# A change to a kernel

A Trainium2 kernel in raw Bass. Each change is traced through the code before it is run; then its result is given, and at the end why.

## The inputs

From the reference program:

~~~python
D_MODEL = 1024
BATCH = 1
SEQ = 512
DEPTH = 1
DEC_BATCH = 8
DEC_SEQ = 1
PAST_LEN = 2048
PAGE_SIZE = 128
MIX_WIDTH = D_MODEL
HEAD_DIM = 64
ATTN_WIDTH = MIX_WIDTH // 2
N_Q_HEADS = ATTN_WIDTH // HEAD_DIM
N_KV_HEADS = 2
GQA_GROUP = N_Q_HEADS // N_KV_HEADS
KV_WIDTH = N_KV_HEADS * HEAD_DIM
WINDOW = 128
GM_WIDTH = MIX_WIDTH - ATTN_WIDTH
GM_GROUPS = 4
GM_DIM = GM_WIDTH // GM_GROUPS
CHUNK = 128
D_FF = 2816
PLE_DIM = 256
IN_COLS = ATTN_WIDTH + 2 * KV_WIDTH + 2 * GM_WIDTH
SPLITS = (ATTN_WIDTH, ATTN_WIDTH + KV_WIDTH, ATTN_WIDTH + 2 * KV_WIDTH,
          ATTN_WIDTH + 2 * KV_WIDTH + GM_WIDTH)
RMS_EPS = 1e-6
LN_EPS = 1e-5
ATTN_SCALE = HEAD_DIM ** -0.5
kernel_name = "hymba_swa_sink_gmlp_macaron_step"
_drawn_inputs = setup_inputs
def setup_inputs(seed: int = 0) -> dict:
    key = jax.random.key(seed)
    ks = iter(jax.random.split(key, 40))
    f32 = jnp.float32
    L, D, F = DEPTH, D_MODEL, D_FF
    def nrm(shape, scale):
        return jax.random.normal(next(ks), shape, f32) * scale
    def gain(shape):
        return 1.0 + nrm(shape, 0.05)
    return {
        "x_prompt": nrm((BATCH, SEQ, D), 1.0),
        "x_sample": nrm((DEC_BATCH, DEC_SEQ, D), 1.0),
        "cache_k_win": nrm((L, DEC_BATCH, WINDOW, N_KV_HEADS, HEAD_DIM), 1.0),
        "cache_v_win": nrm((L, DEC_BATCH, WINDOW, N_KV_HEADS, HEAD_DIM), 1.0),
        "p_prompt": nrm((L, BATCH, SEQ, PLE_DIM), 1.0),
        "p_sample": nrm((L, DEC_BATCH, DEC_SEQ, PLE_DIM), 1.0),
        "g_ffn1": gain((L, D)),
        "w1_ffn1": nrm((L, D, F), D ** -0.5),
        "w3_ffn1": nrm((L, D, F), D ** -0.5),
        "w2_ffn1": nrm((L, F, D), F ** -0.5),
        "g_mix": gain((L, D)),
        "w_in": nrm((L, D, IN_COLS), D ** -0.5),
        "b_in": nrm((L, IN_COLS), 0.02),
        "attn_sinks": nrm((L, N_Q_HEADS), 0.5),
        "gm_ln_g": gain((L, GM_WIDTH)),
        "gm_ln_b": nrm((L, GM_WIDTH), 0.02),
        "gm_w_s": nrm((L, GM_GROUPS, CHUNK, CHUNK), CHUNK ** -0.5),
        "gm_b_s": 1.0 + nrm((L, GM_GROUPS, CHUNK), 0.1),
        "w_out": nrm((L, MIX_WIDTH, D), MIX_WIDTH ** -0.5),
        "b_out": nrm((L, D), 0.02),
        "g_ffn2": gain((L, D)),
        "w1_ffn2": nrm((L, D, F), D ** -0.5),
        "w3_ffn2": nrm((L, D, F), D ** -0.5),
        "w2_ffn2": nrm((L, F, D), F ** -0.5),
        "g_ple": gain((L, D)),
        "w_ple_gate": nrm((L, D, D), D ** -0.5),
        "w_ple_proj": nrm((L, PLE_DIM, D), PLE_DIM ** -0.5),
        "g_final": gain((D,)),
    }
def setup_inputs(seed=0):
    import zlib
    import numpy as np
    out = dict(_drawn_inputs(seed))
    spreads = {}
    factors = {'attn_sinks': 8.0, 'gm_ln_b': 2.855, 'b_out': 3.337, 'g_ffn2': 3.458, 'g_ple': 169.957}
    for name, (base, spread) in spreads.items():
        noise = np.random.default_rng([zlib.crc32(name.encode()), seed]).standard_normal(out[name].shape)
        drawn = base * np.exp(spread * noise) if base else spread * noise
        out[name] = __import__('jax').numpy.asarray(drawn.astype(out[name].dtype))
    for name, factor in factors.items():
        out[name] = (out[name] * factor).astype(out[name].dtype)
    return out
~~~

## The kernel

This version passes the check below. Parts that the changes do not touch are left out, as marked.

~~~python
import collections
from contextlib import ExitStack
import concourse.bass as bass
from concourse import mybir
F32 = mybir.dt.float32
F32R = mybir.dt.float32r
I32 = mybir.dt.int32
ALU = mybir.AluOpType
ACT = mybir.ActivationFunctionType
AX_X = mybir.AxisListType.X
P = 128
D, FF, PLE = 1024, 2816, 256
TP, TS = 512, 8
T = TP + TS
HALF = T // 2
NB = TP // P
KD, KF, KP = D // P, FF // P, PLE // P
HD, NQ, NKV, GQ = 64, 8, 2, 4
GM, GG = 512, 4
W = 128
# ... lines 21 to 32 left out
LAST_HALVES = tuple((m, h) for h in range(2) for m in range(N_WHOLE, KD))
ITEM_UNIT = (3, 4, 5, 6, 7, 8, 9, 10)
C_BOUT, C_Q, C_K, C_V, C_U, C_G, C_FIN, C_LNG, C_LNB, N_COLS = 32, 40, 44, 45, 46, 50, 54, 62, 66, 70
# ... lines 36 to 43 stand in the diff
X_DIRECT = (0, 1, 4, 5, 6, 7)
X_BY_DVE = (2, 3)
X_BY_ACT = (0, 1, 7, 4, 5, 6)
# ... lines 47 to 51 left out
CHUNKS = ((0, 1), (9, 10))
DN_CHUNKS = ((2, 3, 4, 5), (6, 7, 8))
H_SLOT = (2, 3, 0, 1, 2, 3, 0, 1, 2, 3, 0)
UNITS = ()
for pair_ in range(2, KF // 2):
    UNITS += (("up", pair_, 0),)
    for chunk_, pairs_ in enumerate(DN_CHUNKS):
        if pair_ == pairs_[-1] + 1:
            UNITS += tuple(("dn", chunk_, i) for i in range(KD // 2))
    UNITS += (("up", pair_, 1),)
# ... lines 62 to 68 stand in the diff
UNIT_STEPS = ("w_sum13", "w_hi_a", "w_sum24", "w_hi_13", "w_lo_a", "w_hi_24", "w_lo_13", "w_hi_22", "w_lo_24",
              "w_lo_22")
def ffn_loads():
# ... lines 72 to 84 stand in the diff
        if kind == "up":
            return [("w", "up", n) for n in arg[0]]
        return [("w", "down", arg[0], m) for m in arg[1]]
# ... lines 88 to 98 left out
    at = {}
    def put(n, place, *what):
# ... lines 101 to 108 stand in the diff
        put(n + 1, "d", ("h", p))
        if p not in DN_PAIRS:
            put(n + 1, "e", ("h_hi", p), ("h_lo", p))
        else:
            put(n + 1, "e", ("h_hi", p), ("h_sum", p), ("hs_hi", p))
            if any(p == pairs[-1] for pairs in DN_CHUNKS):
                put(n + 1, "f", ("h_lo", p), ("hs_lo", p))
            else:
                put(n + 2, "b", ("h_lo", p))
                put(n + 2, "c", ("hs_lo", p))
    def finish(n):
        kind, p, i = UNITS[n]
        if kind == "dn":
# ... lines 122 to 128 stand in the diff
                steps += side[n]
        elif kind == "unit":
            n, = arg
# ... lines 132 to 137 stand in the diff
            steps.append(("prod", n, 1))
            if behind:
                steps.append(("comb", n - 1))
            steps += at.get((n, "a"), []) + q[0]
            steps += [("prod", n, 5), ("seed", n)] + q[1] + at.get((n, "b"), [])
            if behind:
                steps.append(("prod", n - 1, 4))
            steps += [("snap", n, 5)] + q[2] + at.get((n, "c"), []) + [("prod", n, 6)]
            if behind:
                steps += finish(n - 1)
            steps += at.get((n, "d"), []) + q[3] + [("prod", n, 2), ("snap", n, 6)] + at.get((n, "e"), []) + q[4]
            if is_dn:
                steps.append(("dn_b", n))
            steps.append(("prod", n, 3))
# ... lines 152 to 157 stand in the diff
            q = [ahead[a:b] for a, b in zip([0] + cut, cut)]
# ... lines 159 to 177 stand in the diff
        return [("in", u) for u in range(N_IN)]
    return [("gate", 0), ("proj", 0), ("proj", 1)] + [("gate", m) for m in range(1, KD)]
def weight_plan(steps):
    done, count = {}, 0
    for s in range(2):
        for kind, *arg in steps:
# ... lines 184 to 195 left out
        for key in (last_keys(0) + [("out", m) for m in range(KD)] if s == 0 else last_keys(1)):
            count += 1
            done[key] = count
    used, arrived = [0] * 14, collections.Counter()
    cell, slot, free, raw, index = {}, {}, {}, {}, {}
    def tile(key, s_, parts=1):
        c = SLOT_CELL[s_]
        slot[key], cell[key] = s_, c
        free[key] = max(used[c], used[c + 1])
        used[c] = used[c + 1] = done[key]
        arrived[s_] += 16 * parts
        raw[key] = arrived[s_]
        index[key] = len(index)
    for s in range(2):
        half = s
        for kind, *arg in ffn_loads():
            if kind == "unit":
                j, = arg
                g = N_UNIT * s + j
                key = ("unit", s, j)
                b = 7 * half
                cell[key], slot[key] = b, half
                for r, (name, *_) in PRODUCT.items():
                    free[(name, s, j)] = used[b + CELL[name]]
                    used[b + CELL[name]] = done[("prod", s, j, r)]
                for name, lane, parts in (("a11", 3 * half, 1), ("a12", 6 + half, 1),
# ... lines 222 to 227 stand in the diff
                    order = (1, 2, 0) if s == 1 and kind == "up" and arg[0][0] == 0 else (0, 1, 2)
                    tile(key, 3 * half + order[r])
            half = 1 - half
        if s == 0:
            n = 0
            for key in last_keys(0) + [("out", m) for m in range(KD)]:
                q = key[0] == "in" and IN_ORDER[key[1]][0] == "q"
                tile(key, MIX_SLOTS[n % 4], NKV if q else 3 if key[0] == "out" else 1)
# ... lines 236 to 240 left out
def mixer_steps():
# ... lines 242 to 272 left out
    def put(u, k, *stages):
        extra[(u, k)] = list(stages) + extra.get((u, k), [])
# ... lines 275 to 288 left out
    steps = []
# ... lines 290 to 299 left out
def hybrid_decoder_layer(nc, a, o):
    steps = mixer_steps()
    ffn = ffn_steps()
    done, cell, slot, free, raw, index = weight_plan(ffn)
    with ExitStack() as ctx:
        def sb(name, shape, dt=F32, scope=ctx):
            return scope.enter_context(nc.sbuf_tensor(name, shape, dt))
        def skip(scope, nbytes, name):
            sb(name, [P, nbytes // 4], scope=scope)
        def sem(name):
            return ctx.enter_context(nc.semaphore(name))
# ... lines 311 to 332 left out
        with ExitStack() as s:
            wh = sb("w_hi", [P, 14, 512], F32R, s)
            with ExitStack() as under:
                w_raw = sb("w_raw", [P, 14, 512], scope=under)
            wl = sb("w_lo", [P, 14, 512], F32R, s)
# ... lines 338 to 342 left out
            with ExitStack() as under:
                skip(under, 4 * Q * 4, "skip_t4")
                h_hi = sb("h_hi", [P, KD, T], F32R, under)
                h_lo = sb("h_lo", [P, KD, T], F32R, under)
            hop_hi = sb("hop_hi", [P, 4, 7, Q], F32R, s)
            with ExitStack() as under:
                hop = sb("hop", [P, 4, 7, Q], scope=under)
            hop_lo = sb("hop_lo", [P, 4, 7, Q], F32R, s)
# ... lines 351 to 419 left out
        raw_in = [sem(f"raw_in{i}") for i in range(10)]
        w_hi_ready, w_lo_ready = sem("w_hi_ready"), sem("w_lo_ready")
        unit_done = sem("unit_done")
# ... lines 423 to 434 left out
        sq_added = sem("sq_added")
        stat_summed, root_ready = sem("stat_summed"), sem("root_ready")
        stat_spread, rstd_ready = sem("stat_spread"), sem("rstd_ready")
# ... lines 438 to 449 stand in the diff
        mix_in = sem("mix_in")
        cache_in, ws_in = sem("cache_in"), sem("ws_in")
# ... lines 452 to 487 left out
        def pair(i, width=HALF):
            return ps[:, 2 * i:2 * i + 2, 0:width]
# ... lines 490 to 492 left out
            return ap.rearrange("p (h t) -> p h t", h=2)
        def col(c):
# ... lines 495 to 501 stand in the diff
        def w_cells(t, s, n, name, count=1):
            c = cell[("unit", s, n)] + CELL[name]
            return t[:, c:c + count, 0:k_tiles(n) * P]
        def w_second(s, n, i):
            width = k_tiles(n) * P
            return w_a2[:, (N_UNIT * s + n) % 2, i * width:(i + 1) * width].unsqueeze(1)
        def w_part(s, n, k_half, m):
# ... lines 509 to 512 left out
            k0, k1 = 2 * DN_CHUNKS[p][0], 2 * DN_CHUNKS[p][-1] + 2
# ... lines 514 to 519 left out
        def slot_read(s, p):
            before = [q for q in range(p) if H_SLOT[q] == H_SLOT[p]]
            if not before:
                return done[("up", s, N_STD - 1)]
            if before[-1] in CHUNKS[0]:
                return done[("down", s, 0, KD - 1)]
            c = next(c for c in range(len(DN_CHUNKS)) if before[-1] in DN_CHUNKS[c])
            return done[("prod", s, UNIT_OF[("dn", c, KD // 2 - 1)], 4)]
        def h_rows(p):
            return (2, T4 + 1, T4 - B22) if p in DN_PAIRS else (2, 4, 1)
        t4 = tt[:, 0:2, :].rearrange("p a (h t) -> p (a h) t", h=2)
        def flat(ap):
            return ap.rearrange("p a t -> p (a t)")
        def banks(first, step):
            return ps[:, first:first + step + 1:step, 0:HALF]
# ... lines 535 to 550 stand in the diff
            elif key in down_index:
# ... lines 552 to 557 stand in the diff
                eng.wait_ge(gate_lo, late_gates.index(key) + 1)
            else:
                i = summed.index(key)
                eng.wait_ge(lo_in[i % 2], 16 * (i // 2 + 1))
        def std_key(s, arg):
            kind, *rest = arg
            if kind == "next":
                return last_keys(s)[rest[0]]
            return (kind, s, *rest)
        w_dram = {n: a[n][0].rearrange("(k p) c -> p k c", p=P)
# ... lines 568 to 570 left out
        down_names = ("w2_ffn1", "w2_ffn2")
# ... lines 572 to 575 left out
        def _(sp_):
            def slot_free(key):
                if free[key]:
                    sp_.wait_ge(unit_done, free[key])
            def load(key, src):
                slot_free(key)
                kn = src.shape[1]
                dst = w_at(w_raw, key).rearrange("p (k c) -> p k c", k=kn)
                sp_.dma_start(dst, src).then_inc(raw_in[slot[key]], 16)
            def load_unit(s, n):
                g = N_UNIT * s + n
                kn = k_tiles(n)
                if g >= 2:
                    sp_.wait_ge(w_summed, 4 * (g - 2) + 2)
                    sp_.wait_ge(unit_hi, 4 * (g - 1))
                if UNITS[n][0] == "up":
                    _, p, i = UNITS[n]
                    c0 = (2 * p + 1) * P
                    sp_.dma_start(w_a2[:, g % 2, :].rearrange("p (k c) -> p k c", k=KD),
                                  w_dram[up_names[s][i]][:, :, c0:c0 + P]).then_inc(raw_in[8 + g % 2], 16)
                else:
                    for r in range(2):
                        sp_.dma_start(w_second(s, n, r).rearrange("p o (k c) -> p (o k) c", k=kn), w_part(s, n, r, 1)
                                      ).then_inc(raw_in[8 + g % 2], 16)
                for r, name in enumerate(("a11", "a12")):
                    slot_free((name, s, n))
                    lane = 6 + slot[("unit", s, n)] if r else 3 * slot[("unit", s, n)]
                    sp_.dma_start(w_cells(w_raw, s, n, name).rearrange("p o (k c) -> p (o k) c", k=kn),
                                  w_part(s, n, r, 0)).then_inc(raw_in[lane], 16)
            def load_ffn(s, first=0):
                for kind, *arg in ffn_loads():
                    if kind == "unit":
                        load_unit(s, arg[0])
                    elif kind == "up":
# ... lines 610 to 615 stand in the diff
                        for m in ms:
                            load(("down", s, c, m), w_dram[down_names[s]][:, k0:k1, m * P:(m + 1) * P])
            for h, landed in enumerate((x_in, x_in_right)):
                for b in range(NB):
                    part = slice(h * 512, (h + 1) * 512)
                    sp_.dma_start(x_rows[:, b, part], a["x_prompt"][0, b * P:(b + 1) * P, part]).then_inc(landed[b], 16)
# ... lines 622 to 625 left out
            for name in ("g_mix", "g_ffn2", "g_ple", "b_out"):
                sp_.dma_start(rows[r0:r0 + 8, :], a[name][0].rearrange("(k p) -> k p", p=P)).then_inc(rows_in, 16)
# ... lines 628 to 632 left out
            sp_.dma_start(rows[C_K:C_FIN, :], b_in[512:1792].rearrange("(k p) -> k p", p=P)).then_inc(rows_in, 16)
            sp_.dma_start(rows[C_FIN:C_LNG, :], a["g_final"].rearrange("(k p) -> k p", p=P)).then_inc(rows_in, 16)
            for r0, name in ((C_LNG, "gm_ln_g"), (C_LNB, "gm_ln_b")):
                sp_.dma_start(rows[r0:r0 + GG, :], a[name][0].rearrange("(k p) -> k p", p=P)).then_inc(rows_in, 16)
            load_ffn(0, 2)
            offset = {"q": 0, "k": 512, "v": 640, "u": 768, "g": 1280}
            for u, name in enumerate(IN_ORDER):
                key = ("in", u)
                c0 = offset[name[0]] + (int(name[1]) * P if name[0] in "ug" else 0)
                if name[0] == "q":
                    j = int(name[1])
                    slot_free(key)
                    for c in range(NKV):
                        src = w_dram["w_in"][:, :, c * 256 + j * HD:c * 256 + (j + 1) * HD]
                        dst = w_at(w_raw, key).rearrange("p (k c d) -> p k c d", k=KD, c=NKV)[:, :, c, :]
# ... lines 648 to 651 left out
            for m in range(KD):
                key = ("out", m)
                slot_free(key)
                dst = w_at(w_raw, key).rearrange("p (k c) -> p k c", k=KD)
# ... lines 656 to 673 left out
            for b in (2, 3):
                sp_.wait_ge(y_ready[b], 2)
                sp_.dma_start(o["y_prompt"][0, b * P:(b + 1) * P, :], y[:, b, :]).then_inc(out_done, 16)
            sp_.wait_ge(y_ready[NB], 2)
            sp_.dma_start(o["y_sample"].rearrange("b t d -> (b t) d"), y[0:TS, NB, :]).then_inc(out_done, 16)
            sp_.wait_ge(y_ready[0], 2)
            sp_.dma_start(o["y_prompt"][0, 0:P, :], y[:, 0, :]).then_inc(out_done, 16)
            sp_.wait_ge(out_done, 16 * 13)
        @block.scalar
        def _(act):
            def split_hi(key):
                act.wait_ge(raw_in[slot[key]], raw[key])
                nc.scalar.activation(w_at(wh, key), w_at(w_raw, key), ACT.Copy).then_inc(w_hi_ready, 1)
                if key in summed:
                    act.wait_ge(w_hi_ready, index[key] + 1)
# ... lines 689 to 698 stand in the diff
                nc.scalar.activation(rstd[:, 0:TP], ps[:, 6, :], ACT.Copy).then_inc(rstd_ready, 1)
# ... lines 700 to 707 stand in the diff
                            pass
                        else:
                            act.wait_ge(h_ready, 13 * s + f)
                        act.wait_ge(a_ready, 4 * s + f + 1)
                        nc.scalar.activation(tb, ta, ACT.Silu).then_inc(silu_ready, 1)
                    elif kind == "up" and arg[0] == 1:
                        spread(2 * s)
                    elif kind == "xo_hi":
# ... lines 716 to 719 left out
                        else:
                            act.wait_ge(xo_summed, 4 * s + 1 + (T1, T3, T2, T4).index(op))
                        nc.scalar.activation(xo_at(xo_hi, op), xo_at(xo_raw, op),
                                             ACT.Copy).then_inc(xo_hi_ready, 1)
                    elif kind == "w_hi_a":
                        j, = arg
                        half = slot[("unit", s, j)]
                        act.wait_ge(raw_in[3 * half], raw[("a11", s, j)])
# ... lines 728 to 750 left out
                    elif kind == "seed":
                        j, = arg
                        b = 3 * (j % 2)
                        act.wait_ge(unit_done, done[("prod", s, j, 1)])
                        nc.scalar.activation(ps[:, b + 1, 0:Q], ps[:, b, 0:Q], ACT.Copy).then_inc(seeded, 1)
                    elif kind == "snap":
# ... lines 757 to 759 left out
                        act.wait_ge(unit_done, done[("prod", s, j, r)])
                        if g:
                            act.wait_ge(combined, g)
                        nc.scalar.activation(snap[:, 0 if r == 5 else 1, :], ps[:, b + 2 if r == 5 else b, 0:Q], ACT.Copy,
                                             scale=1.0 if UNITS[j][0] == "up" else 0.5).then_inc(snapped, 1)
                    elif kind == "silu":
                        j, = arg
                        g = N_UNIT * s + j
                        p = UNITS[j][1]
                        b = 3 * (j % 2)
                        act.wait_ge(combined, g + 1)
                        nc.scalar.activation(t4[:, 2:4, :], t4[:, 2:4, :], ACT.Silu)
                        act.wait_ge(unit_done, done[("prod", s, j, 4)])
                        act.wait_ge(h_ready, 13 * s + 4 + p - 2)
# ... lines 774 to 780 stand in the diff
                                             ACT.Copy).then_inc(h_hi_ready, 1)
                    elif kind == "hs_hi":
                        p, = arg
                        act.wait_ge(h_summed, 3 * (len(DN_PAIRS) * s + p - 1))
                        act.wait_ge(unit_done, slot_read(s, p))
                        nc.scalar.activation(flat(hop_hi[:, H_SLOT[p], 3:7, :]), flat(hop[:, H_SLOT[p], 3:7, :]),
                                             ACT.Copy).then_inc(hs_hi_ready, 1)
                    elif kind == "x_add" and arg[0]:
                        x_hi(2 * s + 1, arg[1])
                    elif kind == "p_split" and s:
                        act.wait_ge(p_ready, KP)
                        nc.scalar.activation(p_hi[:], p_t[:], ACT.Copy).then_inc(pple_hi, 1)
# ... lines 793 to 853 left out
            for kind, *arg in steps:
# ... lines 855 to 870 left out
                elif kind == "evac":
# ... lines 872 to 882 left out
                    else:
                        dst = {"q": q_t[:, j, :], "k": k_t[:], "v": v_t[:]}[name[0]]
# ... lines 885 to 1095 left out
        def _(dve):
# ... lines 1097 to 1114 left out
            def stat_rsqrt(stat):
                if stat:
                    dve.wait_ge(stat_summed, stat)
# ... lines 1118 to 1127 left out
            def x_lo(stat, m):
                dve.wait_ge(xg_hi_ready, 8 * stat + m + 1)
                nc.vector.scalar_tensor_tensor(out=xg[stat][1][:, m, :], in0=x[:, m, :], scalar=col(8 * stat + m),
                                               in1=xg[stat][0][:, m, :].bitcast(F32),
                                               op0=ALU.mult, op1=ALU.subtract).then_inc(xg_lo_ready, 1)
            def take_turned(dst, p):
                nc.vector.tensor_copy(dst[:, 0:TP], ps[:, 2 * p, :])
                return nc.vector.tensor_copy(dst[:, TP:T], ps[:, 2 * p + 1, 0:TS])
            def ffn_stage(s):
# ... lines 1137 to 1147 stand in the diff
                        if f == 0:
                            dve.wait_ge(rstd_ready, 2 * (2 * s + 1))
                        else:
                            dve.wait_ge(silu_ready, 13 * s + f)
                        dve.wait_ge(unit_done, done[("up", s, 2 * f)])
                        nc.vector.tensor_tensor(halves(ta), pair(STD_PAIR[2 * f]), halves(rstd[:]),
                                                ALU.mult).then_inc(a_ready, 1)
                    elif kind == "swi_b":
# ... lines 1156 to 1159 left out
                        dve.wait_ge(unit_done, done[("up", s, 2 * f + 1)])
                        nc.vector.tensor_tensor(halves(tq), pair(STD_PAIR[2 * f + 1]), halves(rstd[:]),
                                                ALU.mult).then_inc(ab_ready, 1)
                        dve.wait_ge(silu_ready, 13 * s + f + 1)
# ... lines 1164 to 1239 left out
                    elif kind == "comb":
# ... lines 1241 to 1245 left out
                        if kind_ == "up":
                            dve.wait_ge(snapped, 2 * g + 2)
                            if i == 0:
                                dve.wait_ge(h_ready, 13 * s + 4 + p - 2)
                                dst = t4[:, 2:4, :]
                            else:
                                dve.wait_ge(unit_done, slot_read(s, p))
                                dst = hop[:, H_SLOT[p], slice(*h_rows(p)), :]
# ... lines 1254 to 1269 left out
                    elif kind == "dn_a":
# ... lines 1271 to 1273 left out
                        dve.wait_ge(unit_done, done[("prod", s, j, 3)])
# ... lines 1275 to 1277 left out
                    elif kind == "dn_d":
# ... lines 1279 to 1281 left out
                        dve.wait_ge(unit_done, done[("prod", s, j, 4)])
                        nc.vector.scalar_tensor_tensor(out=x[:, m, 0:Q], in0=ps[:, 3 * (j % 2), 0:Q], scalar=0.5,
                                                       in1=x[:, m, 0:Q], op0=ALU.mult, op1=ALU.add).then_inc(x_added, 1)
                    elif kind == "h":
                        p, = arg
                        j = UNIT_OF[("up", p, 1)]
                        g = N_UNIT * s + j
# ... lines 1289 to 1296 stand in the diff
                    elif kind == "h_sum":
                        p, = arg
                        h = hop[:, H_SLOT[p]]
                        before = 3 * (len(DN_PAIRS) * s + p - 2)
                        dve.wait_ge(h_ready, 13 * s + 4 + p - 1)
                        nc.vector.tensor_tensor(h[:, T1:T3 + 1, :], h[:, T4:T4 + 1, :].broadcast_to([P, 2, Q]),
                                                h[:, B11:B22 + 1, :], ALU.subtract).then_inc(h_summed, 1)
                        dve.wait_ge(h_summed, before + 1)
                        nc.vector.tensor_tensor(h[:, T2, :], h[:, B22, :], h[:, T1, :], ALU.subtract).then_inc(h_summed, 1)
                        dve.wait_ge(h_summed, before + 2)
# ... lines 1307 to 1313 stand in the diff
                        nc.vector.tensor_tensor(flat(hop_lo[:, H_SLOT[p], 0:n, :]), flat(hop[:, H_SLOT[p], 0:n, :]),
                                                flat(hop_hi[:, H_SLOT[p], 0:n, :]).bitcast(F32),
                                                ALU.subtract).then_inc(h_lo_ready, 1)
                    elif kind == "hs_lo":
                        p, = arg
                        dve.wait_ge(hs_hi_ready, len(DN_PAIRS) * s + p - 1)
                        nc.vector.tensor_tensor(flat(hop_lo[:, H_SLOT[p], 3:7, :]), flat(hop[:, H_SLOT[p], 3:7, :]),
                                                flat(hop_hi[:, H_SLOT[p], 3:7, :]).bitcast(F32),
                                                ALU.subtract).then_inc(hs_lo_ready, 1)
                    elif kind == "x_add":
                        c, m = arg
                        dve.wait_ge(unit_done, done[("down", s, c, m)])
                        if c:
                            dve.wait_ge(x_added, N_ADDED * (s + 1))
# ... lines 1328 to 1340 stand in the diff
                dve.wait_ge(x_turned, m + 1)
                nc.vector.tensor_copy(x[:, m, 0:TP], ps[:, X_BANK[m], :]).then_inc(x_by_dve, 1)
            def first_x_lo(m):
# ... lines 1344 to 1348 left out
                nc.vector.scalar_tensor_tensor(out=h_lo[:, m, 0:TP], in0=src, scalar=col(m),
                                               in1=h_hi[:, m, 0:TP].bitcast(F32), op0=ALU.mult,
                                               op1=ALU.subtract).then_inc(xg_lo_ready, 1)
# ... lines 1352 to 1357 left out
            def first_lo(n):
                key = first_up[n]
                dve.wait_ge(w_hi_ready, index[key] + 1)
# ... lines 1361 to 1400 left out
            for kind, *arg in steps:
# ... lines 1402 to 1433 left out
                elif kind == "soft":
                    i = arg[0]
                    j, bp, c0 = i // 2, i % 2, 16 * (i % 2)
                    dst = probs[:, bp]
# ... lines 1438 to 1457 left out
                elif kind == "p_scale":
# ... lines 1459 to 1464 left out
                    for r in range(2):
                        for c in range(NKV):
                            item = probs[:, i % 2, c, r, 0:keys(i % 2, r)]
                            at = c0 + 12 + 2 * c + r
# ... lines 1469 to 1680 left out
        def _(pe):
# ... lines 1682 to 1700 left out
            def stat_sum(stat):
                pe.wait_ge(sq_added, 9 * stat)
                for b in range(NB):
                    turn(ps[:, 6, b * P:(b + 1) * P], ssq[:, b * P:(b + 1) * P])
                pe.transpose(ps[0:TS, 7, P:2 * P], ssq[:, TP:T], ident[:]).then_inc(stat_summed, 1)
            def stat_out(stat):
                pe.wait_ge(root_ready, stat + 1)
                for b in range(NB):
                    turn(ps[:, 6, b * P:(b + 1) * P], rs[:, b:b + 1].broadcast_to([P, P]))
                turn(ps[:, 7, 8:8 + TS], rs[0:TS, NB:NB + 1].broadcast_to([TS, P]), TS).then_inc(stat_spread, 1)
# ... lines 1711 to 1716 left out
            def product(s, n, r):
# ... lines 1718 to 1725 left out
                if n == 0:
                    pe.wait_ge(xo_lo_ready, 7 * s + XO_ORDER.index(op) + 1)
                if r == 1:
# ... lines 1729 to 1735 stand in the diff
                            pe.wait_ge(x_added, N_ADDED * s + KD + KD // 2 * p + i_ + 1)
                        elif i_:
                            pe.wait_ge(h_ready, 13 * s + 4 + p - 1)
                        else:
                            pe.wait_ge(silu_ready, 13 * s + 4 + p - 1)
                elif r == 5 and n >= 2:
                    pe.wait_ge(combined, N_UNIT * s + n - 1)
# ... lines 1743 to 1748 left out
                elif r == 4:
                    pe.wait_ge(combined, g + 1)
                kn = k_tiles(n)
                cc = cell[("unit", s, n)] + CELL[name]
                for k in range(kn):
                    if kind == "up":
                        hi = xo_hi[:, op, k, :]
                        lo = xo_t4_lo[:, k, :] if op == T4 else xo_lo[:, op, k, :]
                    else:
                        p = DN_CHUNKS[c][k]
                        hi, lo = hop_hi[:, H_SLOT[p], op, :], hop_lo[:, H_SLOT[p], op, :]
                        if i == 0 and op < T1:
                            pe.wait_ge(h_lo_ready, 11 * s + p + 1)
                        elif i == 0:
                            pe.wait_ge(hs_lo_ready, len(DN_PAIRS) * s + p - 1)
                    for t, (w, m_) in enumerate(((wh, hi), (wh, lo), (wl, hi))):
                        ins = pe.matmul(ps[:, b, 0:Q], w[:, cc, k * P:(k + 1) * P], m_,
                                        start=(first and k == 0 and t == 0), stop=(k == kn - 1 and t == 2),
# ... lines 1767 to 1773 stand in the diff
                    if c:
                        if m == 0:
                            pe.wait_ge(x_added, N_ADDED * (s + 1))
                        elif m == 1:
                            pe.wait_ge(silu_ready, 13 * s + 13)
                        elif m == 2:
                            pe.wait_ge(combined, g0 + N_UNIT)
                        else:
                            pe.wait_ge(x_ready, 16 * s + (1, 2, 3, 5, 6)[m - 3])
# ... lines 1783 to 1790 stand in the diff
                for k in {None: range(kn), 0: range(2), 1: range(2, kn)}[part]:
# ... lines 1792 to 1798 stand in the diff
                            ins = pe.matmul(ps[:, bank + step * h, 0:HALF], w[:, cc, k % 4 * P:(k % 4 + 1) * P],
                                            m_[:, H_SLOT[p], row, :], start=(k == 0 and n == 0),
                                            stop=(k == kn - 1 and n == 2))
                if part != 0:
                    ins.then_inc(unit_done, 1)
            def first_stat_out():
# ... lines 1805 to 1807 left out
            def ffn_stage(s, vectors=None):
                src = xg[2 * s]
                for kind, *arg in ffn:
                    if kind == "up":
                        n, = arg
                        ready, between = None, []
                        if n < 3:
                            if s:
                                pe.wait_ge(x_ready, 8 + 6 + n)
# ... lines 1817 to 1827 stand in the diff
                            pe.wait_ge(rstd_ready, 2 * (2 * s + 1))
                        elif n == 4:
                            pe.wait_ge(a_ready, 4 * s + 1)
                        elif n == 5:
                            pe.wait_ge(ab_ready, 4 * s + 1)
                        elif n == 6:
                            pe.wait_ge(a_ready, 4 * s + 2)
# ... lines 1835 to 1879 left out
            for kind, *arg in steps:
# ... lines 1881 to 1953 left out
                elif kind == "scores":
# ... lines 1955 to 1966 left out
                    for c in range(NKV):
                        part = slice(c * HD, (c + 1) * HD)
                        for r in range(2):
                            b = 2 * bp + r
                            k0 = max(b - 1, 0) * W
# ... lines 1972 to 2156 left out
~~~

## The check

Each version is built for the chip and then run in the instruction-level simulator with its race detector on. The run must end, and the outputs must be finite and agree with the reference within bounds. A version can fail by a data race, a semaphore race, a deadlock, NaN or inf, wrong values, a read of memory that it has not written, or a refusal by the build. The simulator fills memory that was never written with NaN and refuses most reads of bytes that still belong to an earlier tile.

## Change 1, to the kernel above

~~~diff
--- before.py
+++ after.py
@@ -36,8 +36,8 @@
 Q = HALF
 N_IN = 14
 SLOT_CELL = (1, 3, 5, 8, 10, 12)
-MIX_SLOTS = (3, 2, 0, 1)
-LAST_SLOTS = (5, 0, 1, 2, 3, 4)
+MIX_SLOTS = (3, 0, 2, 1)
+LAST_SLOTS = (3, 0, 1, 2, 5, 4)
 CELL = {"a22": 0, "a11": 1, "a12": 2, "s1": 3, "s3": 4, "s2": 5, "s4": 6}
 B21, B11, B22, T1, T3, T2, T4 = range(7)
 X_BANK = (2, 3, 4, 5, 6, 4, 5, 7)
@@ -62,7 +62,9 @@
 UNIT_OF = {unit_: n for n, unit_ in enumerate(UNITS)}
 DN_PAIRS = tuple(p for pairs_ in DN_CHUNKS for p in pairs_)
 GROUPS = ((0, 1), (2, 3, 4), (5, 6, 7))
-LAST_GROUPS = ((0, 1, 2), (3, 4, 5), (6, 7))
+LAST_LOADS = ((0, 1), (2, 3), (4, 5), (6,), (7,))
+LAST_CELL = (1, 5, 3, 0, 0)
+LAST_LOAD = (0, 0, 1, 1, 2, 2, 3, 4)
 N_STD = 8
 N_UNIT = len(UNITS)
 N_ADDED = KD + KD // 2 * len(DN_CHUNKS)
@@ -72,13 +74,11 @@
     loads = [("up", (0, 1, 2)), ("up", (3, 4, 5)), ("up", (6, 7)), ("unit", 0)]
     loads += [("down", 0, ms) for ms in GROUPS]
     loads += [("unit", n) for n in range(1, N_UNIT)]
-    return loads + [("down", 1, ms) for ms in LAST_GROUPS]
+    return loads + [("last",)]
 def ffn_steps():
     loads = ffn_loads()
     steps = []
     def prep(i):
-        if i >= len(loads):
-            return [("w", "next", r) for r in range(3)]
         kind, *arg = loads[i]
         if kind == "unit":
             return [(name, arg[0]) for name in UNIT_STEPS]
@@ -101,8 +101,9 @@
         at[(n, place)] = at.get((n, place), []) + list(what)
     put(0, "b", ("h_hi", 0), ("xo_lo", 6))
     put(0, "c", ("swi_b", 3))
-    put(0, "d", ("h_lo", 0), ("h_hi", 1))
-    put(0, "e", ("h_lo", 1))
+    put(0, "d", ("h_lo", 0))
+    put(0, "e", ("h_hi", 1))
+    put(0, "f", ("h_lo", 1))
     for n, (kind, p, i) in enumerate(UNITS):
         if kind == "dn" or i == 0 or n == N_UNIT - 1:
             continue
@@ -122,7 +123,7 @@
             return [("dn_d", n)]
         return [] if i else [("silu", n)]
     for l, (kind, *arg) in enumerate(loads):
-        ahead = prep(l + 1)
+        ahead = prep(l + 1) if kind != "last" and loads[l + 1][0] != "last" else []
         if kind == "up":
             for n in arg[0]:
                 steps.append(("up", n))
@@ -132,6 +133,9 @@
             is_dn = UNITS[n][0] == "dn"
             if loads[l + 1][0] == "unit":
                 q = [ahead[0:1], ahead[1:3], ahead[3:5], ahead[5:7], ahead[7:10]]
+            elif loads[l + 1][0] == "last":
+                q = [[], [("hi", "last", 0)], [("hi", "last", 1), ("lo", "last", 0)],
+                     [("hi", "last", 2), ("lo", "last", 1)], [("lo", "last", 2)]]
             else:
                 q = [[], ahead[0:1], ahead[1:2], ahead[2:3], []]
             behind = loads[l - 1][0] == "unit"
@@ -152,6 +156,17 @@
             if is_dn:
                 steps.append(("dn_a", n))
             steps += at.get((n, "f"), []) + [("prod", n, 7)]
+        elif kind == "last":
+            n, p = N_UNIT - 1, KF // 2 - 1
+            steps += [("down_a", 0), ("comb", n), ("h_right",), ("h_right_hi",), ("h_right_lo",), ("prod", n, 4)]
+            steps += [("down_a", 1), ("h", p), ("h_hi", p), ("down_a", 2), ("h_lo", p)]
+            between = {2: [("hi", "last", 3)], 3: [("lo", "last", 3), ("hi", "last", 4)], 4: [("lo", "last", 4)],
+                       5: [("lo", "next", 0)]}
+            behind = {4: [("hi", "next", 0), ("p_turn", 0)], 5: [("hi", "next", 1), ("p_turn", 1)],
+                      6: [("lo", "next", 1), ("p_split",), ("hi", "next", 2)], 7: [("p_split_lo",), ("lo", "next", 2)]}
+            for m in range(KD):
+                steps += [("down_b" if m < 3 else "down", *(() if m < 3 else (1,)), m), ("x_add", 1, m)]
+                steps += between.get(m, []) + [("x_lo", m)] + behind.get(m, [])
         else:
             c, ms = arg
             cut = [len(ahead) * (r + 1) // len(ms) for r in range(len(ms))]
@@ -159,19 +174,9 @@
             if c == 0 and ms[0] == 0:
                 steps += [("down", 0, 0), ("comb", 0), ("prod", 0, 4)] + q[0] + [("silu", 0), ("x_add", 0, 0)]
                 steps += [("down", 0, 1)] + q[1] + [("x_add", 0, 1)]
-            elif ms[0] == 0:
-                n, p = N_UNIT - 1, KF // 2 - 1
-                steps += [("down_a", 0), ("comb", n)] + ahead[:1] + [("prod", n, 4), ("down_a", 1)]
-                steps += [("h", p), ("h_hi", p), ("down_a", 2), ("h_lo", p)] + ahead[1:]
-                for m in ms:
-                    steps += [("down_b", m), ("x_add", 1, m)]
             else:
                 for r, m in enumerate(ms):
                     steps += [("down", c, m)] + q[r] + [("x_add", c, m)]
-                    if c == 1 and m in (4, 5):
-                        steps.append(("p_turn", m - 4))
-                    elif c == 1 and m == 6:
-                        steps.append(("p_split",))
     return steps
 def last_keys(s):
     if s == 0:
@@ -222,6 +227,18 @@
                                           ("a2", 8 + g % 2, 2 if UNITS[j][0] == "dn" else 1)):
                     arrived[lane] += 16 * parts
                     raw[(name, s, j)] = arrived[lane]
+            elif kind == "last":
+                for j, ms in enumerate(LAST_LOADS):
+                    key = ("last", s, j)
+                    there = half if j < 4 else 1 - half
+                    c = 7 * there + LAST_CELL[j]
+                    lane = SLOT_CELL.index(c) if c in SLOT_CELL else 6 + there
+                    slot[key], cell[key] = lane, c
+                    free[key] = max(used[c:c + len(ms)])
+                    used[c:c + len(ms)] = [done[("down", s, 1, ms[-1])]] * len(ms)
+                    arrived[lane] += 16 * len(ms)
+                    raw[key] = arrived[lane]
+                    index[key] = len(index)
             else:
                 for r, t in enumerate(arg[-1]):
                     key = ("up", s, t) if kind == "up" else ("down", s, arg[0], t)
@@ -438,12 +455,14 @@
         dve_step = sem("dve_step")
         a_ready, silu_ready, ab_ready = sem("a_ready"), sem("silu_ready"), sem("ab_ready")
         h_ready, h_hi_ready, h_lo_ready = sem("h_ready"), sem("h_hi_ready"), sem("h_lo_ready")
+        h_right_made, h_right_hi, h_right_lo = sem("h_right_made"), sem("h_right_hi"), sem("h_right_lo")
         h_summed, hs_hi_ready, hs_lo_ready = sem("h_summed"), sem("hs_hi_ready"), sem("hs_lo_ready")
         w_summed, unit_hi, unit_lo = sem("w_summed"), sem("unit_hi"), sem("unit_lo")
         a22_negated, lo22_in = sem("a22_negated"), [sem(f"lo22_in{i}") for i in range(2)]
         seeded, snapped, combined = sem("seeded"), sem("snapped"), sem("combined")
         kept_added, x_added = sem("kept_added"), sem("x_added")
         w_negated, down_lo, out_lo = sem("w_negated"), sem("down_lo"), sem("out_lo")
+        next_lo = sem("next_lo")
         lo_in = [sem(f"lo_in{i}") for i in range(2)]
         xn_made, xo_summed = sem("xn_made"), sem("xo_summed")
         xo_hi_ready, xo_lo_ready = sem("xo_hi_ready"), sem("xo_lo_ready")
@@ -495,7 +514,11 @@
             return cols[:, c:c + 1]
         def w_at(t, key):
             c = cell[key]
-            width = 2 * len(CHUNKS[key[2]]) * P if key[0] == "down" else KD * P
+            width = KD * P
+            if key[0] == "down":
+                width = 2 * len(CHUNKS[key[2]]) * P
+            elif key[0] == "last":
+                width = len(LAST_LOADS[key[2]]) * 2 * len(CHUNKS[1]) * P
             return t[:, c:c + 2, :].rearrange("p a c -> p (a c)")[:, 0:width]
         def k_tiles(n):
             return KD // 2 if UNITS[n][0] == "up" else len(DN_CHUNKS[UNITS[n][1]])
@@ -535,16 +558,18 @@
         def down_banks(c, m):
             if c:
                 return LAST_DOWN_BANKS[m]
-            return ((6, 1), (3, 1))[m % 2]
-        down_index = {key: i for i, key in enumerate(key for key in index if key[0] == "down")}
+            return ((3, 1), (6, 1))[m % 2]
+        down_index = {key: i for i, key in enumerate(key for key in index if key[0] in ("down", "last"))}
         summed = [("up", 0, n) for n in range(4, N_STD)] + [("up", 1, n) for n in range(3, N_STD)]
         first_out = [("in", u) for u in range(8, N_IN)] + [("out", m) for m in range(3)]
         low_steps = [("gemm", u - 2, 7) for u in range(8, N_IN)] + [("gemm", 12, 7), ("gemm", 13, 2), ("out", 0, 4)]
         late_gates = [("gate", m) for m in range(4, KD)]
         first_up = [("up", 0, n) for n in range(4)]
-        by_pool = {key: i for i, key in enumerate(key for key in index if key[0] != "down" and key not in summed
-                                                  and key not in first_out and key not in late_gates
-                                                  and key not in first_up)}
+        next_first = last_keys(0)[:3] + last_keys(1)[:3]
+        by_pool = {key: i for i, key in enumerate(key for key in index if key[0] not in ("down", "last")
+                                                  and key not in summed and key not in first_out
+                                                  and key not in late_gates and key not in first_up
+                                                  and key not in next_first)}
         def lo_wait(eng, key):
             if key in by_pool:
                 eng.wait_ge(w_lo_ready, by_pool[key] + 1)
@@ -552,6 +577,8 @@
                 eng.wait_ge(down_lo, down_index[key] + 1)
             elif key in first_out:
                 eng.wait_ge(out_lo, first_out.index(key) + 1)
+            elif key in next_first:
+                eng.wait_ge(next_lo, next_first.index(key) + 1)
             elif key in first_up:
                 eng.wait_ge(up_lo, first_up.index(key) + 1)
             elif key in late_gates:
@@ -610,6 +637,15 @@
                         for n in arg[0]:
                             if n >= first:
                                 load(("up", s, n), w_dram[up_names[s][n % 2]][:, :, n // 2 * P:n // 2 * P + P])
+                    elif kind == "last":
+                        k0, k1 = 2 * CHUNKS[1][0], 2 * CHUNKS[1][-1] + 2
+                        for j, ms in enumerate(LAST_LOADS):
+                            key = ("last", s, j)
+                            slot_free(key)
+                            dst = w_at(w_raw, key).rearrange("p (m k c) -> p m k c", m=len(ms), c=P)
+                            for i, m in enumerate(ms):
+                                sp_.dma_start(dst[:, i], w_dram[down_names[s]][:, k0:k1, m * P:(m + 1) * P]
+                                              ).then_inc(raw_in[slot[key]], 16)
                     else:
                         c, ms = arg
                         k0, k1 = 2 * CHUNKS[c][0], 2 * CHUNKS[c][-1] + 2
@@ -689,10 +725,10 @@
                     nc.scalar.activation(w_at(wl, key), w_at(wh, key).bitcast(F32), ACT.Copy,
                                          scale=-1.0).then_inc(w_negated, 1)
             def x_hi(stat, m):
-                act.wait_ge(sq_added, 9 * stat + m - 8)
                 act.wait_ge(x_ready, 8 * stat + m - 7)
                 nc.scalar.activation(xg[stat][0][:, m, :], x[:, m, :], ACT.Copy,
                                      scale=col(8 * stat + m)).then_inc(xg_hi_ready, 1)
+                act.wait_ge(sq_added, 9 * stat + m - 8)
                 nc.scalar.activation(sq[:], x[:, m, :], ACT.Square).then_inc(sq_made, 1)
             def spread(stat):
                 act.wait_ge(stat_spread, stat + 1)
@@ -700,8 +736,14 @@
                 nc.scalar.activation(rstd[:, TP:T], ps[:, 7, 8:8 + TS], ACT.Copy).then_inc(rstd_ready, 1)
             def ffn_stage(s):
                 for kind, *arg in ffn:
-                    if kind == "w":
+                    if kind in ("w", "hi"):
                         split_hi(std_key(s, arg))
+                    elif kind == "h_right_hi":
+                        p = KF // 2 - 1
+                        act.wait_ge(h_right_made, s + 1)
+                        act.wait_ge(unit_done, slot_read(s, p))
+                        nc.scalar.activation(flat(hop_hi[:, H_SLOT[p], 2:4, :]), flat(hop[:, H_SLOT[p], 2:4, :]),
+                                             ACT.Copy).then_inc(h_right_hi, 1)
                     elif kind == "swi_a":
                         f, = arg
                         if f == 0:
@@ -774,7 +816,7 @@
                         nc.scalar.activation(t4[:, 0:2, :], ps[:, b:b + 2, 0:Q], ACT.Silu).then_inc(silu_ready, 1)
                     elif kind == "h_hi":
                         p, = arg
-                        n = 3 if p in DN_PAIRS else 4
+                        n = 3 if p in DN_PAIRS else 4 if p < 2 else 2
                         act.wait_ge(h_ready, 13 * s + (2 * p + 2 if p < 2 else 4 + p - 1))
                         act.wait_ge(unit_done, slot_read(s, p))
                         nc.scalar.activation(flat(hop_hi[:, H_SLOT[p], 0:n, :]), flat(hop[:, H_SLOT[p], 0:n, :]),
@@ -1137,11 +1179,28 @@
                 if s:
                     dve.wait_ge(out_done, 16 * 8)
                 for kind, *arg in ffn:
-                    if kind == "w" and arg[0] == "down":
+                    if kind == "w" and arg[0] == "down" or kind == "lo" and arg[0] == "last":
                         key = std_key(s, arg)
                         dve.wait_ge(w_hi_ready, index[key] + 1)
                         nc.vector.tensor_tensor(w_at(wl, key), w_at(w_raw, key), w_at(wh, key).bitcast(F32),
                                                 ALU.subtract).then_inc(down_lo, 1)
+                    elif kind == "lo":
+                        key = std_key(s, arg)
+                        dve.wait_ge(w_hi_ready, index[key] + 1)
+                        nc.vector.tensor_tensor(w_at(wl, key), w_at(w_raw, key), w_at(wh, key).bitcast(F32),
+                                                ALU.subtract).then_inc(next_lo, 1)
+                    elif kind == "h_right":
+                        p = KF // 2 - 1
+                        dve.wait_ge(silu_ready, 13 * s + 13)
+                        dve.wait_ge(combined, N_UNIT * (s + 1))
+                        right = hop[:, H_SLOT[p], 2:4, :]
+                        nc.vector.tensor_tensor(right, right, t4[:, 2:4, :], ALU.mult).then_inc(h_right_made, 1)
+                    elif kind == "h_right_lo":
+                        p = KF // 2 - 1
+                        dve.wait_ge(h_right_hi, s + 1)
+                        nc.vector.tensor_tensor(flat(hop_lo[:, H_SLOT[p], 2:4, :]), flat(hop[:, H_SLOT[p], 2:4, :]),
+                                                flat(hop_hi[:, H_SLOT[p], 2:4, :]).bitcast(F32),
+                                                ALU.subtract).then_inc(h_right_lo, 1)
                     elif kind == "swi_a":
                         f, = arg
                         n = 4 * s + f
@@ -1289,8 +1348,9 @@
                         b = 3 * (j % 2)
                         dve.wait_ge(silu_ready, 13 * s + 4 + p - 1)
                         dve.wait_ge(combined, g + 1)
-                        right = hop[:, H_SLOT[p], slice(*h_rows(p)), :]
-                        nc.vector.tensor_tensor(right, right, t4[:, 2:4, :], ALU.mult)
+                        if p in DN_PAIRS:
+                            right = hop[:, H_SLOT[p], slice(*h_rows(p)), :]
+                            nc.vector.tensor_tensor(right, right, t4[:, 2:4, :], ALU.mult)
                         dve.wait_ge(unit_done, done[("prod", s, j, 4)])
                         nc.vector.tensor_tensor(hop[:, H_SLOT[p], B21:B11 + 1, :], t4[:, 0:2, :], ps[:, b:b + 2, 0:Q],
                                                 ALU.mult).then_inc(h_ready, 1)
@@ -1307,7 +1367,7 @@
                         nc.vector.tensor_tensor(h[:, T4, :], h[:, B21, :], h[:, T2, :], ALU.subtract).then_inc(h_summed, 1)
                     elif kind == "h_lo":
                         p, = arg
-                        n = 3 if p in DN_PAIRS else 4
+                        n = 3 if p in DN_PAIRS else 4 if p < 2 else 2
                         dve.wait_ge(h_hi_ready, 11 * s + p + 1)
                         if n == 3:
                             dve.wait_ge(h_summed, 3 * (len(DN_PAIRS) * s + p - 1))
@@ -1328,13 +1388,13 @@
                         nc.vector.scalar_tensor_tensor(out=halves(x[:, m, :]), in0=banks(*down_banks(c, m)), scalar=0.5,
                                                        in1=halves(x[:, m, :]), op0=ALU.mult,
                                                        op1=ALU.add).then_inc(x_ready if c else x_added, 1)
-                        if c:
-                            x_lo(2 * s + 1, m)
+                    elif kind == "x_lo":
+                        x_lo(2 * s + 1, *arg)
                     elif kind == "p_turn" and s:
                         k, = arg
                         dve.wait_ge(p_turned, k + 1)
                         take_turned(p_t[:, k, :], 3 - k).then_inc(p_ready, 1)
-                    elif kind == "p_split" and s:
+                    elif kind == "p_split_lo" and s:
                         dve.wait_ge(pple_hi, 1)
                         nc.vector.tensor_tensor(p_lo[:], p_t[:], p_hi[:].bitcast(F32), ALU.subtract).then_inc(pple_lo, 1)
             def x_copy(m):
@@ -1729,7 +1789,7 @@
                     if n == 0:
                         pe.wait_ge(ab_ready, 4 * s + 3)
                     elif n == 1:
-                        pe.wait_ge(x_added, N_ADDED * s + KD)
+                        pe.wait_ge(x_added, N_ADDED * s + KD - 1)
                     else:
                         kind_, p, i_ = UNITS[n - 2]
                         if kind_ == "dn":
@@ -1767,7 +1827,8 @@
                                         skip_group_check=True)
                 ins.then_inc(unit_done, 1)
             def down(s, c, m, part=None):
-                key = ("down", s, c, m)
+                key = ("last", s, LAST_LOAD[m]) if c else ("down", s, 0, m)
+                at = cell[key] + (m - LAST_LOADS[LAST_LOAD[m]][0] if c else 0)
                 g0 = N_UNIT * s
                 if part != 1:
                     lo_wait(pe, key)
@@ -1783,8 +1844,10 @@
                             if m == 5:
                                 pe.wait_ge(h_ready, 13 * s + 13)
                     elif m == 0:
+                        pe.wait_ge(a_ready, 4 * s + 4)
+                    elif m == 1:
                         pe.wait_ge(ab_ready, 4 * s + 4)
-                    elif m > 1:
+                    else:
                         pe.wait_ge(x_added, N_ADDED * s + m - 1)
                 kn = 2 * len(CHUNKS[c])
                 bank, step = down_banks(c, m)
@@ -1792,7 +1855,9 @@
                     p = CHUNKS[c][k // 2]
                     if m == 0 and k % 2 == 0:
                         pe.wait_ge(h_lo_ready, 11 * s + p + 1)
-                    cc = cell[key] + k // 4
+                    if c and m == 0 and p == KF // 2 - 1:
+                        pe.wait_ge(h_right_lo, s + 1)
+                    cc = at + k // 4
                     for n, (w, m_) in enumerate(((wh, hop_hi), (wh, hop_lo), (wl, hop_hi))):
                         for h in range(2):
                             row = (B21, B22)[h] if k % 2 else (B11, T1)[h]
@@ -1817,11 +1882,11 @@
                             if n == 0:
                                 ready = (xg_lo_ready, 16 * s)
                                 if s:
-                                    between = [(6, lambda: stat_sum(2))]
+                                    between = [(7, lambda: stat_sum(2))]
                             elif n == 1:
                                 if not s:
                                     pe.wait_ge(x_by_act, 2)
-                                between = [(6, lambda: stat_out(2))] if s else [(3, vectors), (6, first_stat_out)]
+                                between = [(7, lambda: stat_out(2))] if s else [(3, vectors), (6, first_stat_out)]
                             elif not s:
                                 pe.wait_ge(x_by_act, 6)
                         elif n == 3:
~~~

### Trace

1. The hunks, in order.
 - Constants: MIX_SLOTS and LAST_SLOTS are permuted. LAST_LOADS, LAST_CELL and LAST_LOAD replace LAST_GROUPS.
 - ffn_loads and ffn_steps: the chunk-1 down weights become one ("last",) load with its own steps (h_right, h_right_hi, h_right_lo, x_lo, p_split_lo, "hi"/"lo" of last and next). h_lo 0, h_hi 1 and h_lo 1 slide later in unit 0.
 - weight_plan: cells, lanes and free counts for the last loads.
 - Semaphores: h_right_made, h_right_hi, h_right_lo and next_lo are added.
 - w_at, down_banks, down_index, by_pool, lo_wait: last keys, swapped banks, next_first.
 - SP: loads of the last keys.
 - ACT: x_hi waits reordered, h_right_hi added, h_hi row count changed.
 - DVE: low splits, h_right, h_right_lo, h without its right half for some pairs, h_lo row count, x_lo split off.
 - PE: product 1's wait, down's key, waits and cell, stat places.

2. Cells of the last loads. LAST_CELL (1, 5, 3, 0, 0) with widths of 2, 2, 2, 1 and 1 tiles gives cells 1-2, 5-6, 3-4 and 0 in one half, and cell 0 of the other half. A tile is 2 * 2 * 128 = 512 columns, exactly one cell. `at = cell[key] + (m - LAST_LOADS[LAST_LOAD[m]][0] if c else 0)` gives for m=0 cell 1, m=1 cell 2, m=5 cell 4, m=7 cell 0; k//4 is 0 for k<4. w_at takes two cells and cuts to 512 for the single tiles. Nothing overlaps within the stage, and `free[key] = max(used[c:c + len(ms)])` covers earlier readers.

3. Lanes. Cells 1, 3, 5 (or 8, 10, 12) are in SLOT_CELL; cells 0 and 7 take lanes 6 and 7, shared with a12. Could a count be met by another DMA? Both DMAs of a two-tile load are counted before `raw[key] = arrived[lane]`, and the wait is for the total. Load 4 shares its lane with the last unit's a12 and first waits for that unit's reader of a22; the product table is left out, so that one ordering cannot be followed to its end here. The printed lines show no fault.

4. Banks of chunk 0. Now m=0 uses (3,1), banks 3 and 4; m=1 uses banks 6 and 7. Waits: m=0 on a_ready 4s+4, m=1 on ab_ready 4s+4, m>=2 on x_added m-1, which is the add of m-2 on the same pair. Product 1 of unit 1 uses banks from 3 upward; its wait for KD-1 = 7 adds covers m=6, the last user of banks 3 and 4, and m=7 is on 6 and 7. STD_PAIR is left out. The swap is consistent with the reduced count.

5. x_hi. The ACT copy into xg now precedes `act.wait_ge(sq_added, 9 * stat + m - 8)`, but Square into sq still follows it, so sq keeps its guard. DVE's x_lo(m) waits xg_hi_ready 8*stat+m+1, given in the ACT's x_add step m. DVE order: x_add m, low splits, x_lo m for m=3 to 5, and for m=6 and 7 the low splits after x_lo m; ACT order: x_hi m, then hi splits. For m=3, lo last 3 needs hi last 3, which ACT does right after x_hi(2). For m=5, lo next 0 needs hi next 0, placed after step 4. No cycle appears.

6. The last block's order. down_a 0, comb n, h_right (DVE), h_right_hi (ACT), h_right_lo (DVE), prod 4, and so on. h_right waits silu_ready 13s+13 and combined N_UNIT*(s+1): the count is 4 standard silus plus 9 for p=2..10, so 13 is reached by ("up", 10, 0). h_right_hi waits slot_read(s, 10); H_SLOT[10]=0, the earlier users of slot 0 are 2 and 6, and the last product of chunk 1 of the dn units is done long before. down_b 0 waits h_lo_ready 11s+11 and h_right_lo s+1. These all progress.

7. Who now makes rows 2 and 3 of each pair? DN_CHUNKS = ((2, 3, 4, 5), (6, 7, 8)), so DN_PAIRS is 2..8. CHUNKS = ((0, 1), (9, 10)). Two pairs outside DN_PAIRS therefore pass through units: 9 and 10. The new h does `if p in DN_PAIRS:` around the right multiply, so both 9 and 10 skip it. h_right fixes `p = KF // 2 - 1` = 22//2 - 1 = 10 and is emitted once, in the last block.

8. Does anything else give pair 9 its right half? Its steps come from the loop over UNITS at ("up", 9, 1): `put(n + 1, "d", ("h", p))`, then `put(n + 1, "e", ("h_hi", p), ("h_lo", p))`. In h_hi and h_lo, `n = 3 if p in DN_PAIRS else 4 if p < 2 else 2` gives 2 for p=9. Only rows 0:2 of hop_hi and hop_lo in slot H_SLOT[9]=3 are written. Before the change n was 4 and the multiply ran. comb writes hop rows slice(2, 4, 1) of slot 3, raw, with no silu factor and no split.

9. Who reads them? down with c=1 and k=0 or 1 has p = CHUNKS[1][0] = 9: `row = (B21, B22)[h] if k % 2 else (B11, T1)[h]` gives rows 2 and 3 for h=1. So hop_hi and hop_lo, slot 3, rows 2 and 3 are streamed for all eight m. Their last writer is pair 5 (H_SLOT[5]=3, in DN_PAIRS): h_hi and h_lo wrote rows 0:3, hs_hi and hs_lo wrote 3:7. Those bytes are written, finite and belong to the same tensor; their writers were waited for by the dn products of chunk 0 on PE, in earlier instructions, so neither an unordered access nor an unwritten read arises.

10. Size of the error. For the right 260 tokens, FF tiles 18 and 19 out of 22 use pair 5's B22 and T1 values in place of pair 9's activations, in both stages. About an eleventh of the FF sum is replaced by unrelated terms, a relative error of some 0.4 of that contribution, added into x with scalar 0.5. That is far above any rounding.

11. Remaining places. next_lo: next_first is taken out of by_pool, and DVE gives next_lo in the order 0, 1, 2 for each s, matching its index. p_split_lo follows p_split and waits pple_hi. New operands are SBUF elementwise ops and ACT copies, legal for their engines. The loop guard `kind != "last" and ...` keeps loads[l + 1] in range.

12. Weighing. The certain fault, on every schedule, is pair 9's missing right half: finite stale rows enter the chunk-1 down product. The unresolved lane sharing is only possible, not shown. The forecast is a run that ends, with wrong values.

Verdict before the run: it gives wrong values (chance of passing: 4 in 100).

### Result

The version read memory that it had not written, or went out of bounds.

~~~text
RuntimeError: Attempt to read data for sbuf tensor hop_lo (id: 35) accessed memory that's potentially conflicting with
  - hop (line 323, 
~~~

## Trying a fix

Steps 7 and 8 found it: pair 9 loses its right multiply and split. The message's hop_lo (id 35) overlays the raw hop it names (line 323). Pair 9's comb rewrites hop rows 2 and 3 of slot 3, so hop_lo's stale rows do not survive for down.

~~~diff
--- before.py
+++ after.py
@@ -817,5 +817,5 @@
                     elif kind == "h_hi":
                         p, = arg
-                        n = 3 if p in DN_PAIRS else 4 if p < 2 else 2
+                        n = 3 if p in DN_PAIRS else 2 if p == KF // 2 - 1 else 4
                         act.wait_ge(h_ready, 13 * s + (2 * p + 2 if p < 2 else 4 + p - 1))
                         act.wait_ge(unit_done, slot_read(s, p))
@@ -1349,5 +1349,5 @@
                         dve.wait_ge(silu_ready, 13 * s + 4 + p - 1)
                         dve.wait_ge(combined, g + 1)
-                        if p in DN_PAIRS:
+                        if p < KF // 2 - 1:
                             right = hop[:, H_SLOT[p], slice(*h_rows(p)), :]
                             nc.vector.tensor_tensor(right, right, t4[:, 2:4, :], ALU.mult)
@@ -1368,5 +1368,5 @@
                     elif kind == "h_lo":
                         p, = arg
-                        n = 3 if p in DN_PAIRS else 4 if p < 2 else 2
+                        n = 3 if p in DN_PAIRS else 2 if p == KF // 2 - 1 else 4
                         dve.wait_ge(h_hi_ready, 11 * s + p + 1)
                         if n == 3:
~~~

Pair 9 again multiplies rows 2 and 3 and splits four rows before its h_lo_ready count, which down waits for. Only pair 10 keeps the separate h_right path, so its rows are made once. No semaphore count or allocation changes. What remains is a second fault hidden behind this one, in the shared lanes 6 and 7, the swapped banks or the left-out pool and mixer code; that is less likely than a pass. Chance of passing: 85 in 100.

The patched version passed the check.

The run confirms that the three hunks together lift the refusal and that the outputs agree; no hunk was tested alone, and the patched version was not run on a chip. The patch cures the fault: pair 9 gets its multiply and both four-row splits back. It adds no wait and gives up no part of the change, since `h_right` serves pair 10 only.

## Why change 1 failed

The deciding rule is that in the simulator, for most reads, bytes last written under one tensor may not be read under a second tensor laid over them until they have been written under that second one. It comes from the stated check and the message. `under` closes before `hop_lo` is allocated, so a row of `hop` becomes readable as `hop_lo` only once a low split has written it. For pair 9 that split is `h_lo` alone, and before the change its n was 4. A chip would be harmed (not run): by the code, raw products serve as the low part beside pair 5's stale `hop_hi`.

The trace in hindsight. Steps 7 and 8 found the right lines; step 9 went wrong. It said of the rows in `hop_hi` and `hop_lo` that "Their last writer is pair 5" and that they "belong to the same tensor". That holds for `hop_hi`. For `hop_lo` it assumed storage separate from `hop`, although step 8 had already noted that `comb` writes the rows raw. Step 9's "nor an unwritten read arises" is false.

Step 10's error size rests on the same premise, and step 12's forecast of wrong values follows from it: the refusal ended the run instead. The lane sharing left open in step 3 is unchanged in the patched version, and no run shows a fault there. Step 1 also has a slip that does not touch the verdict: `("h_lo", 0)` stays in place "d", and only `("h_hi", 1)` and `("h_lo", 1)` move later in unit 0.

To carry over. When a change narrows the rows of an in-place split, check each pair that the new guard selects against the rows its consumer reads, and follow the last writer of those bytes through every tensor allocated over them.
